# A change to a kernel

A Trainium2 kernel in Tile. Each change is traced through the code before it is run; then its result is given, and at the end why.

## The inputs

From the reference program:

~~~python
D_MODEL = 1024
BATCH = 1
SEQ = 256
DEPTH = 1
POOL_WINDOWS = (2, 4, 8, 16)
POOL_GROUPS = 4
POOL_GROUP_DIM = 128
POOL_WIDTH = POOL_GROUPS * POOL_GROUP_DIM
ATTN_HEADS = 8
ATTN_HEAD_DIM = 128
ATTN_WIDTH = ATTN_HEADS * ATTN_HEAD_DIM
KV_DIM = ATTN_HEAD_DIM
IDX_HEADS = 4
IDX_DIM = 64
TOPK_MAX = 256
Q_BLOCK = 128
N_BUCKETS = 32
MAX_DISTANCE = 128
N_MEM = 256
MEM_HEADS = 4
MEM_HEAD_DIM = 128
MEM_WIDTH = MEM_HEADS * MEM_HEAD_DIM
D_FF = -(-8 * D_MODEL // (3 * 256)) * 256
EPS = 1e-6
IN_SPLITS = (POOL_WIDTH, ATTN_WIDTH, KV_DIM, KV_DIM, IDX_HEADS * IDX_DIM, IDX_DIM, IDX_HEADS, D_MODEL, D_MODEL)
IN_WIDTH = sum(IN_SPLITS)
DEPTH_2 = 2
N_A_LAYERS = DEPTH_2 // 2
N_B_LAYERS = DEPTH_2 - N_A_LAYERS
DN_ALPHA = (2.0 * DEPTH_2) ** 0.25
DN_BETA = (8.0 * DEPTH_2) ** -0.25
LN_EPS = 1e-5
FFN_DIM = int(math.ceil(8 * D_MODEL / 3 / 256)) * 256
SGU_HIDDEN = 4 * D_MODEL
SGU_HALF = SGU_HIDDEN // 2
SGU_GROUPS = 8
SGU_GROUP_DIM = SGU_HALF // SGU_GROUPS
def setup_inputs(seed=0):
    out = dict(first_inputs(seed))
    for name, value in second_inputs(seed + 1).items():
        if name != "x":
            out[name + "_2"] = value
    return out
def setup_inputs(seed=0):
    import zlib
    import numpy as np
    out = dict(_drawn_inputs(seed))
    spreads = {}
    factors = {'norm_mix_post': 3.62,
     'pool_scale': 3.472,
     'norm_mem_pre': 4.209,
     'norm_mem_kv': 2.9,
     'norm_mem_post': 4.056,
     'norm_ffn_pre': 3.812,
     'norm_ffn_post': 16.072,
     'rel_table_2': 4.115,
     'sgu_ln_g_2': 8.0,
     'sgu_ln_b_2': 51.23,
     'sgu_b_s_2': 4.786,
     'cmp_b1_2': 24.293}
    for name, (base, spread) in spreads.items():
        noise = np.random.default_rng([zlib.crc32(name.encode()), seed]).standard_normal(out[name].shape)
        drawn = base * np.exp(spread * noise) if base else spread * noise
        out[name] = jnp.asarray(drawn.astype(out[name].dtype))
    for name, factor in factors.items():
        out[name] = (out[name] * factor).astype(out[name].dtype)
    return out
~~~

## The kernel

This version passes the check below. Parts that the changes do not touch are left out, as marked.

~~~python
from contextlib import ExitStack
import numpy as np
import concourse.bass as bass
import concourse.tile as tile
from concourse import mybir
from concourse._compat import with_exitstack
F32 = mybir.dt.float32
F32R = mybir.dt.float32r
BF = mybir.dt.bfloat16
I32 = mybir.dt.int32
AF = mybir.ActivationFunctionType
ALU = mybir.AluOpType
AX = mybir.AxisListType
P = 128
DN = 4.0 ** 0.25
NEG = -1e30
RB = 3
NG4 = 38
NG2 = 7
def shape_constants():
    c = {}
    c["ident"] = np.eye(P)
# ... lines 23 to 25 left out
    c["tril"] = (t[None, :] <= t[:, None]).astype(np.float64)
    tt = np.arange(256)
    i = np.arange(16) - 1
    mc = np.where((tt[:, None] >= 16 * i[None, :] + 31) & (i[None, :] >= 0), 0.0, NEG)
    c["cmask"] = mc.reshape(2, P, 16).transpose(1, 0, 2).reshape(P, 32)
    c["rvalid"] = (tt >= 31).astype(np.float64).reshape(2, P).T
    c["hrow"] = (np.arange(P)[:, None] // 16 == np.arange(8)[None, :]).astype(np.float64)
    d = np.maximum(255 - np.arange(384), 0)
# ... lines 34 to 54 left out
    for k, v in c.items():
        off[k] = (o, v.shape[1])
        cols.append(np.asarray(v, np.float32))
        o += v.shape[1]
    return np.ascontiguousarray(np.concatenate(cols, 1)), off
CONSTS, COFF = shape_constants()
class Stream:
    def __init__(self, nc, raw_tile, piece_tile, specs, order):
        self.nc, self.raw_tile, self.piece_tile = nc, raw_tile, piece_tile
        self.specs, self.order = specs, order
        self.plist = [(c, i) for c, k in enumerate(order) for i in range(specs[k]["np"])]
        self.raw, self.ready = {}, {}
        self.n_dma = self.n_split = self.n_use = self.n_free = 0
        self.depth = 4
    def load(self, n):
        while self.n_dma < min(n, len(self.order)):
            c = self.n_dma
            sp = self.specs[self.order[c]]
            t = self.raw_tile()
            K, W = sp["K"], sp["W"]
            v = t[:, :K * W].rearrange("p (k w) -> p k w", k=K)
            if "pad" in sp:
                self.nc.gpsimd.memset(t[:, :K * W], 0.0)
                v_in = v[:, :, :sp["pad"]]
            else:
                v_in = v
            self.nc.sync.dma_start(v_in, sp["src"])
            self.raw[c] = v
            self.n_dma += 1
    def split(self):
        c, i = self.plist[self.n_split]
        self.load(c + 1)
        sp = self.specs[self.order[c]]
        raw, K, W, n = self.raw[c], sp["K"], sp["W"], sp["np"]
        if sp["mode"] == "c":
            k, w = K, W // n
            v = raw[:, :, i * w:(i + 1) * w]
        else:
            k, w = K // n, W
            v = raw[:, i * k:(i + 1) * k, :]
        hi, lo = [self.piece_tile()[:, :k * w].rearrange("p (k w) -> p k w", k=k) for _ in range(2)]
        self.nc.scalar.activation(hi, v, AF.Copy)
        self.nc.vector.tensor_tensor(lo, v, hi, op=ALU.subtract)
        self.ready[c, i] = (hi, lo)
        self.n_split += 1
        if self.n_split == len(self.plist) or self.plist[self.n_split][0] != c:
            self.load(c + 1 + RB)
    def use(self, key, i):
        while self.n_split <= self.n_use:
            self.split()
        c, j = self.plist[self.n_use]
        assert (self.order[c], j) == (key, i), ((self.order[c], j), (key, i))
        self.n_use += 1
        return self.ready.pop((c, j))
    def free(self, n=1, pump=2):
        self.n_free += n
        self.pump(pump)
    def pump(self, n=99):
        while n > 0 and self.n_split < len(self.plist) and self.n_split - self.n_free < self.depth:
            self.split()
            n -= 1
@with_exitstack
def block_pair_kernel(ctx, tc, A, out, order, stop=None):
    nc = tc.nc
    ctx.enter_context(tc.manual_schedule())
    sb = ctx.enter_context(tc.tile_pool(name="sb", bufs=1))
    pp = ctx.enter_context(tc.tile_pool(name="pp", bufs=1, space=bass.MemoryType.PSUM))
    dr = ctx.enter_context(tc.tile_pool(name="dr", bufs=1, space=bass.MemoryType.DRAM))
    def g4(shape, dt=F32, name="g4"):
        return sb.tile(shape, dt, name=name, tag="g4", bufs=NG4)
    def g2(shape, dt=F32, name="g2"):
        return sb.tile(shape, dt, name=name, tag="g2", bufs=NG2)
    def sm(shape, dt=F32, name="sm"):
        return sb.tile(shape, dt, name=name, tag="sm", bufs=16)
    def wps(shape, name="wps"):
        return pp.tile(shape, F32, name=name, tag="wps", bufs=4)
    def aps(shape, name="acc"):
        return pp.tile(shape, F32, name=name, tag="acc", bufs=2)
    mm = nc.tensor.matmul
    act = nc.scalar.activation
    tt = nc.vector.tensor_tensor
    ts = nc.vector.tensor_scalar
    stt = nc.vector.scalar_tensor_tensor
    cp = nc.vector.tensor_copy
    specs = {}
    def kview(ap):
        return ap.rearrange("(k p) c -> p k c", p=P)
    def wA(name, ap, c0, c1, W=256):
        r = kview(ap)
        for j, c in enumerate(range(c0, c1, W)):
            specs[name, j] = dict(src=r[:, :, c:c + W], K=r.shape[1], W=W, np=2, mode="c")
    def wB(name, ap):
        r = kview(ap)
        for j in range(r.shape[1] // 2):
            specs[name, j] = dict(src=r[:, 2 * j:2 * j + 2, :], K=2, W=1024, np=2, mode="k")
    def wN(name, ap, c0, W):
        r = kview(ap)
        k = 2048 // W
        for j in range(8 // k):
            specs[name, j] = dict(src=r[:, j * k:(j + 1) * k, c0:c0 + W], K=k, W=W, np=2, mode="k")
    def w_ffn(g, u, d, wg, wu, g0, u0, wd):
        wA(g, wg, g0, g0 + 2816)
        wA(u, wu, u0, u0 + 2816)
        for n in (g, u):
            for j in range(2):
                specs[n, j]["mode"] = "k"
        wB(d, wd)
# ... lines 162 to 194 left out
    specs["ng", 0] = dict(src=kview(w_qg)[:, :, 1024:1072], K=8, W=128, np=1, mode="c", pad=48)
    wB("no", A["nsa_w_o_2"][0])
    st = Stream(nc, lambda: sb.tile([P, 2048], F32, name="raw", tag="raw", bufs=RB),
                lambda: g4([P, 1024], F32R, name="wp"), specs, order)
    def bcast(ap, n=1024, name="row"):
        t = g4([P, n], name=name)
        nc.gpsimd.dma_start(t, bass.AP(tensor=ap.tensor, offset=ap.offset, ap=[[0, P], [1, n]]))
        return t
# ... lines 203 to 206 left out
    cst = sb.tile([P, ncst], F32, name="cst")
    nc.scalar.dma_start(cst[:, :P], A["consts"][:, :P])
    def C(name):
        o, n = COFF[name]
        return cst[:, o:o + n]
# ... lines 212 to 216 left out
    for e in (1e-6, 1e-5, 4e-5):
        eps[e] = sb.tile([P, 1], F32, name=f"eps{len(eps)}")
        nc.gpsimd.memset(eps[e], e)
    identb = sb.tile([P, P], BF, name="identb")
    nc.gpsimd.tensor_copy(identb, ident)
    def rstd_begin(var, e, mul=1.0):
        s = sm([P, 1], name="sd")
        act(s, var, AF.Sqrt, bias=eps[e], scale=mul)
        v = sm([P, 1], name="nv")
        ts(v, var, -0.5 * mul, -0.5 * e, op0=ALU.mult, op1=ALU.add)
        return s, v
    def rstd_end(sv):
        s, v = sv
        r = sm([P, 1], name="r")
        nc.vector.reciprocal(r, s)
        stt(v, r, r, v, op0=ALU.mult, op1=ALU.mult)
        stt(r, v, 1.5, r, op0=ALU.add, op1=ALU.mult)
        return r
    def rstd(var, e, mul=1.0):
        return rstd_end(rstd_begin(var, e, mul))
    def junk(dt=BF):
        return sb.tile([P, 1024], dt, name="junk", tag="junk", bufs=1)
    def split_store(hi, lo, src, scale=None):
        if scale is None:
            act(hi, src, AF.Copy)
            tt(lo, src, hi, op=ALU.subtract)
        else:
            act(hi, src, AF.Copy, scale=scale)
            stt(lo, src, scale, hi, op0=ALU.mult, op1=ALU.subtract)
    def new_T(nk=8):
        return [[g4([P, 4, 256], F32R, name="T") for _ in range(nk // 4)] for _ in range(2)]
    def to_T(src, X, a):
        s = (slice(None), slice(None), slice(a * P, (a + 1) * P))
        for q in range(2):
            p = wps([P, 4, P], name="tp")
            for j in range(4):
                k = 4 * q + j
                nc.tensor.transpose(p[:, j], src[:, k * P:(k + 1) * P], ident)
            split_store(X[0][q][s], X[1][q][s], p)
    def mmA(o, W, X, c=0):
        hi, lo = W
        K = hi.shape[1]
        s = slice(c * P, (c + 1) * P)
        for k in range(K):
            xh, xl = X[0][k // 4][:, k % 4, :], X[1][k // 4][:, k % 4, :]
            mm(o, hi[:, k, s], xh, start=(k == 0), stop=False)
            mm(o, hi[:, k, s], xl, start=False, stop=False)
            mm(o, lo[:, k, s], xh, start=False, stop=(k == K - 1))
    def mmB(o, X, k, a, W, kk, n0, n1, first, last):
        hi, lo = W
        s = slice(a * P, (a + 1) * P)
        xh, xl = X[0][k // 4][:, k % 4, s], X[1][k // 4][:, k % 4, s]
        mm(o, xh, hi[:, kk, n0:n1], start=first, stop=False)
        mm(o, xh, lo[:, kk, n0:n1], start=False, stop=False)
        mm(o, xl, hi[:, kk, n0:n1], start=False, stop=last)
    def chunkA(key, X, evac, pump=2):
        p = wps([P, 2, 256], name="pA")
        for i in range(2):
            mmA(p[:, i, :], st.use(key, i), X)
            if i == 0:
                st.free(1, pump)
        evac(p)
        st.free(1, pump)
    def natA(keys, X, evac, keep, a, n, hook=None, at=6, pump=0):
        np = 0
        for key, psum, c0 in keys:
            k = i = 0
            while k < 8:
                if np == at and hook is not None:
                    hook()
                if a == 0:
                    keep[key, i] = st.use((key[0], key[1] + i // 2), i % 2)
                W = keep[key, i]
                for kk in range(W[0].shape[1]):
                    mmB(psum[:, c0:c0 + n], X, k, a, W, kk, 0, n, k == 0, k == 7)
                    k += 1
                if a == 1:
# ... lines 294 to 297 left out
    def outB(name, nch, Xof, chain, before=None, lead=3, mid=None, hooks=None, pump=2, end=None):
        hooks = dict(hooks or {})
        if mid is not None:
            hooks[1, 1, 2 * lead - 2] = mid
        def hook(*at):
            if at in hooks:
                hooks[at]()
        acc = [aps([P, 1024]) for _ in range(2)]
        def part(a, j, i, W, ns):
            X, k0 = Xof(j)
            first, last = j == 0 and i == 0, j == nch - 1 and i == 1
            if end is not None and a == 1 and j == nch - lead - 1 and i == 1:
                last = True
            for n in ns:
                mmB(acc[a][:, n * 512:(n + 1) * 512], X, k0 + i, a, W, 0, n * 512, (n + 1) * 512, first, last)
        for j in range(nch):
            if before is not None:
                before(j)
            if j < nch - lead:
                for i in range(2):
                    W = st.use((name, j), i)
                    for a in range(2):
                        part(a, j, i, W, (0, 1))
                    st.free(1, pump)
        tail = [(j, i) for j in range(nch - lead, nch) for i in range(2)]
        Ws = {}
        for n in range(2):
            for t, (j, i) in enumerate(tail):
                hook(0, n, t)
                if n == 0:
                    Ws[j, i] = st.use((name, j), i)
                part(0, j, i, Ws[j, i], (n,))
        chain(0, acc[0])
        if end is not None:
            for n in range(4):
                p = wps([P, 256], name="pe")
                for t, (j, i) in enumerate(tail):
                    X, k0 = Xof(j)
                    mmB(p, X, k0 + i, 1, Ws[j, i], 0, n * 256, (n + 1) * 256, t == 0, t == len(tail) - 1)
                end(n, acc[1], p)
            return acc
        for n in range(2):
            for t, (j, i) in enumerate(tail):
                hook(1, n, t)
                part(1, j, i, Ws[j, i], (n,))
                if n == 1:
                    st.free(1, pump=0)
        return acc
    HC = [slice(0, 512), slice(512, 1024)]
    def sumsq(y, parts):
        s2 = sm([P, 2], name="ss")
        n = 1024 // parts
        for i in range(parts):
            act(junk()[:, :n], y[:, i * n:(i + 1) * n], AF.Square, accum_out=s2[:, i:i + 1])
        if parts == 1:
            return s2[:, 0:1]
        s = sm([P, 1], name="s1")
        tt(s, s2[:, 0:1], s2[:, 1:2], op=ALU.add)
        return s
    def rms_pre(xs, row):
        r = rstd(sumsq(xs, 2), 1e-6, 1.0 / 1024)
        h = g4([P, 1024], name="hn")
        for c in HC:
            stt(h[:, c], xs[:, c], r, row[:, c], op0=ALU.mult, op1=ALU.mult)
        return h
    def rms_post(y, xo, xn, row, between=None):
        s = sumsq(y, 1)
        for c in HC:
            tt(xn[:, c], y[:, c], row[:, c], op=ALU.mult)
        sv = rstd_begin(s, 1e-6, 1.0 / 1024)
        if between is not None:
            between()
        r = rstd_end(sv)
        for c in HC:
            stt(xn[:, c], xn[:, c], r, xo[:, c], op0=ALU.mult, op1=ALU.add)
    def ln_post(y, ho, hn, rg, rb, alpha, e):
        bs = sm([P, 2, 6], name="bs")
        for c in HC:
            stt(hn[:, c], ho[:, c], alpha, y[:, c], op0=ALU.mult, op1=ALU.add)
        for i, c in enumerate(HC):
            nc.vector.bn_stats(bs[:, i], hn[:, c])
        ln_apply(bs, hn, rg, rb, e)
    def ln_apply(bs, hn, rg, rb, e):
        mv = sm([P, 2], name="mv")
        nc.vector.bn_aggr(mv, bs)
        sv = rstd_begin(mv[:, 1:2], e)
        for c in HC:
            stt(hn[:, c], hn[:, c], mv[:, 0:1], rg[:, c], op0=ALU.subtract, op1=ALU.mult)
        r = rstd_end(sv)
        for c in HC:
            stt(hn[:, c], hn[:, c], r, rb[:, c], op0=ALU.mult, op1=ALU.add)
    def ln_end(ho, hn, rg, rb, alpha, e):
        got = []
        def end(n, y, p):
            if n == 0:
                got.extend([sm([P, 4, 6], name="be"), g4([P, 1024], name="hn")])
                hn[1] = got[1]
                for c in HC:
                    stt(got[1][:, c], ho[1][:, c], alpha, y[:, c], op0=ALU.mult, op1=ALU.add)
            c = slice(n * 256, (n + 1) * 256)
            tt(got[1][:, c], got[1][:, c], p, op=ALU.add)
            nc.vector.bn_stats(got[0][:, n], got[1][:, c])
            if n == 3:
                ln_apply(*got, rg, rb, e)
        return end
    def finish(t):
        for a in range(2):
            for c, eng in zip(HC, (nc.sync, nc.scalar)):
                eng.dma_start(out[0, a * P:(a + 1) * P, c], t[a][:, c])
    def table(f):
        nc.scalar.preload_act_table(f)
    def ffn(X, chain1, T1, ng, nu, nd, chain, mid=None, end=None):
        Z = {}
        keep = {}
        pg = {}
        zn = {}
        def nat(a, hook=None):
            pg[a] = [wps([P, 512], name="pn") for _ in range(2)]
            keys = [((n, j), pg[a][s], 256 * j) for j in range(2) for s, n in enumerate((ng, nu))]
            def evac():
                z = g2([P, 512], name="fs")
                act(z, pg[a][0], AF.Silu)
                tt(z, z, pg[a][1], op=ALU.mult)
                zn[a] = z
            natA(keys, X, evac, keep, a, 256, hook, pump=1)
        Z01 = []
        def zT(a):
            if a == 0:
                Z01.extend(g4([P, 4, 256], F32R, name="Z01") for _ in range(2))
            p = wps([P, 4, P], name="tz")
            for k in range(4):
                nc.tensor.transpose(p[:, k], zn[a][:, k * P:(k + 1) * P], ident)
            s = (slice(None), slice(None), slice(a * P, (a + 1) * P))
            split_store(Z01[0][s], Z01[1][s], p)
        def gate_up(j, hook=None):
            ps = []
            for n in (ng, nu):
                if n == nu and hook is not None:
                    hook()
                p = wps([P, 2, 256], name="pf")
                for i in range(2):
                    mmA(p[:, i, :], st.use((n, j), i), X)
                    st.free()
                ps.append(p)
            s = g2([P, 2, 256], name="fs")
            act(s, ps[0], AF.Silu)
            tt(s, s, ps[1], op=ALU.mult)
            zh = g2([P, 2, 256], F32R, name="zh")
            zl = g2([P, 2, 256], F32R, name="zl")
            act(zh, s, AF.Copy)
            tt(zl, s, zh, op=ALU.subtract)
            Z[j] = ([zh], [zl]), 0
        def before(j):
            if j == 0:
                chain1()
                table(AF.Silu)
                st.pump(3)
                nat(0, T1)
                st.pump(1)
                nat(1)
                zT(0)
                gate_up(2, lambda: zT(1))
                for i in range(2):
                    Z[i] = ([Z01[0]], [Z01[1]]), 2 * i
            elif 2 <= j < 10:
                gate_up(j + 1)
        def chain0(a, acc):
            table(AF.Sqrt)
            chain(a, acc)
        return outB(nd, 11, lambda j: Z[j], chain0, before, mid=mid, end=end)
    X0 = new_T()
    h = [None, None]
    table(AF.Sqrt)
    h[0] = rms_pre(x[0], row_pre)
    st.pump(1)
    to_T(h[0], X0, 0)
    st.pump(1)
    nc.scalar.dma_start(cst[:, P:], A["consts"][:, P:ncst])
    flip = sb.tile([P, P], F32R, name="flip")
    nc.gpsimd.tensor_copy(flip, C("flip"))
    h[1] = rms_pre(x[1], row_pre)
    keep = {}
    pu = [wps([P, 512], name="pu") for _ in range(2)]
    un = [g2([P, 512], name="un") for _ in range(2)]
    st.pump(2)
    natA([(("u", 0), pu[0], 0)], X0, lambda: act(un[0], pu[0], AF.Copy), keep, 0, 512)
    to_T(h[1], X0, 1)
    st.depth = 8
# ... lines 486 to 490 left out
    def load_table(tab, H, tag):
        tb = sb.tile([32, H], F32, name="tb" + tag)
        nc.gpsimd.dma_start(tb, tab)
        return tb
    def toeplitz(tb, H, tag):
        p = wps([P, 384], name="pv")
        mm(p[:H], tb, C("onehot")[:32, :], start=True, stop=True)
        full = g2([16, 384], name="vf" + tag)
        v = g4([16, 2, 384], F32R, name="v" + tag)
        cp(full[:H], p[:H])
        nc.vector.memset(full[:H, 256:384], NEG)
        cp(v[:H, 0], full[:H])
        tt(v[:H, 1], full[:H], v[:H, 0], op=ALU.subtract)
        d = dr.tile([H, 2, 384], F32, name="d" + tag)
        nc.gpsimd.dma_start(d, v[:H].bitcast(F32))
        return d
    def load_toeplitz(d, h0, nh):
        t = []
        for s in range(2):
            H = g4([P, nh, 256], F32R, name="H")
            nc.gpsimd.dma_start(H, bass.AP(tensor=d.tensor, offset=d.offset + (h0 * 2 + s) * 384,
                                           ap=[[1, P], [768, nh], [1, 256]]))
            t.append(H)
        return t
    tab2 = load_table(A["rel_table_2"], 16, "2")
    dtab1 = toeplitz(load_table(A["rel_bias_table"], 8, "1"), 8, "1")
    H1 = [load_toeplitz(dtab1, 4 * i, 4) for i in range(2)]
    kT = sb.tile([P, 256], F32, name="kT")
    vnat = sb.tile([P, 2, P], F32, name="vnat")
    vT = g2([P, 256], name="vT")
    def ev_kv(p):
        act(kT, p[:, 0], AF.Copy)
        cp(vT, p[:, 1])
# ... lines 524 to 527 left out
    W = st.use(("kw", 0), 0)
# ... lines 529 to 537 left out
    wsb = sb.tile([P, 2, 4], F32, name="wsb")
    def scores(a):
# ... lines 540 to 543 left out
        R = g4([P, 4, nk], name="R")
# ... lines 545 to 548 left out
        for hd in range(1, 4):
            stt(cur, R[:, hd], wsb[:, a, hd:hd + 1], cur, op0=ALU.mult, op1=ALU.add)
        stt(cur, C("causal")[:, 256 - nk:], 1e8, cur, op0=ALU.mult, op1=ALU.add)
        return s
    def topk(sc, rounds):
        for r in rounds:
            m8 = [sm([P, 8], name="m8") for _ in range(2)]
            for a in range(2):
                nc.vector.max(m8[a], sc[a][:, r % 2, :P * (a + 1)])
            for a in range(2):
                nk = P * (a + 1)
                nc.vector.match_replace(out=sc[a][:, (r + 1) % 2, :nk], in_to_replace=m8[a],
                                        in_values=sc[a][:, r % 2, :nk], imm_value=-3e38)
    def select(a, s):
        nk = P * (a + 1)
        mb = sb.tile([P, 256], BF, name="mb", tag="mb", bufs=2)
        ts(mb[:, :nk], s[:, 0, :nk], -3e38, NEG, op0=ALU.not_equal, op1=ALU.mult)
        masks[a] = mb
    qT = [g4([P, 4, 256], name="qT") for _ in range(2)]
    def do_q(j):
        chunkA(("q", j), X0, lambda p: act(qT[j // 2][:, 2 * (j % 2):2 * (j % 2) + 2, :], p, AF.Copy,
                                           scale=128.0 ** -0.5))
# ... lines 571 to 577 left out
    prow = sb.tile([4, P], F32, name="prow")
    nc.gpsimd.dma_start(prow, A["pool_scale"].rearrange("(g p) -> g p", p=P))
    psc = sb.tile([P, 4], F32, name="psc")
    sgp = [g4([P, 4, 256], name="sgp") for _ in range(2)]
    sga = [g4([P, 4, 256], name="sga") for _ in range(2)]
    def do_gate(n, t, j):
        chunkA((n, j), X0, lambda p: act(t[j // 2][:, 2 * (j % 2):2 * (j % 2) + 2, :], p, AF.Sigmoid))
# ... lines 585 to 605 left out
    U = {}
# ... lines 607 to 619 left out
    def f_mix():
        U["MX"] = new_T(4)
        MX = U["MX"]
        for i in range(2):
            p = wps([P, 2, 256], name="pmx")
            for j in range(2):
                g = 2 * i + j
                mm(p[:, j, :], pwt[:, g, :], U["pT"][:, g, :], start=True, stop=True)
            for j in range(2):
                g = 2 * i + j
                split_store(MX[0][0][:, g, :], MX[1][0][:, g, :], p[:, j, :], scale=psc[:, g:g + 1])
    def f_pp(j, i):
        W = st.use(("pp", j), i)
        p = wps([P, 2, 256], name="pA")
        for c in range(2):
            mmA(p[:, c, :], W, U["MX"], c)
        t = sgp[j][:, 2 * i:2 * i + 2, :]
        tt(t, t, p, op=ALU.mult)
        st.free()
    AT = new_T()
    LG, PN = {}, {}
    def logits(a, hg):
        nk = P * (a + 1)
        L = aps([P, 4, nk], name="lg")
# ... lines 644 to 653 left out
    def softmax_max(L, n):
        nm = sm([P, n], name="nm")
        nc.vector.tensor_reduce(nm, L, axis=AX.X, op=ALU.max, negate=True)
        return nm
    def softmax_exp(L, n, Pt, nm):
        ssum = sm([P, n], name="ssum")
        for i in range(n):
            act(Pt[:, i, :], L[:, i, :], AF.Exp, bias=nm[:, i:i + 1], accum_out=ssum[:, i:i + 1])
        return ssum
    def softmax_scale(n, Pt, ssum, gate=None):
        rr = sm([P, n], name="rr")
        nc.vector.reciprocal(rr, ssum)
        if gate is not None:
            tt(rr.rearrange("p (h b) -> p h b", b=2), rr.rearrange("p (h b) -> p h b", b=2), gate, op=ALU.mult)
        w = Pt.shape[-1]
        if w == P:
            tt(Pt, Pt, rr[:, :, None].to_broadcast([P, n, w]), op=ALU.mult)
        else:
            for i in range(n):
                ts(Pt[:, i, :], Pt[:, i, :], rr[:, i:i + 1], None, op0=ALU.mult)
    def softmax_rows(L, n, Pt):
        softmax_scale(n, Pt, softmax_exp(L, n, Pt, softmax_max(L, n)))
    def soft(a, hg):
        Pt = g4([P, 4, P * (a + 1)], name="P")
        softmax_rows(LG.pop((a, hg)), 4, Pt)
        PN[a, hg] = Pt
    PTs = {}
    def pt(a, hg):
        Pt = PN.pop((a, hg))
        PT = g4([P, a + 1, 4, P], name="PT")
        for s in range(a + 1):
            q = wps([P, 4, P], name="tP")
            for hd in range(4):
                nc.tensor.transpose(q[:, hd], Pt[:, hd, s * P:(s + 1) * P], ident)
            if s == 0:
                cp(PT[:, s], q)
            else:
                act(PT[:, s], q, AF.Copy)
        PTs[a, hg] = PT
    def pv(a, hg):
        PT = PTs.pop((a, hg))
        o = wps([P, 4, P], name="po")
        for s in range(a + 1):
            mm(o, vnat[:, s, :], PT[:, s], start=(s == 0), stop=(s == a))
        sl = (slice(None), slice(None), slice(a * P, (a + 1) * P))
        split_store(AT[0][hg][sl], AT[1][hg][sl], o)
    logits(0, 0)
# ... lines 701 to 732 left out
    M = new_T()
    XM = new_T()
    hm = [None, None]
    for j in range(4):
        def ev(p, j=j):
            s = g2([P, 2, 256], name="mg")
            sl = (slice(None), slice(2 * (j % 2), 2 * (j % 2) + 2), slice(None))
            tt(s, sga[j // 2][sl], p, op=ALU.mult)
            tt(s, s, sgp[j // 2][sl], op=ALU.add)
            act(M[0][j // 2][sl], s, AF.Copy)
            tt(M[1][j // 2][sl], s, M[0][j // 2][sl], op=ALU.subtract)
        if j == 0:
            for a in range(2):
# ... lines 746 to 750 left out
    row_mpre = bcast(A["norm_mem_pre"])
    x1 = [g4([P, 1024], name="x1") for _ in range(2)]
    h = [None, None]
    def chain_m(a, acc):
        rms_post(acc, x[a], x1[a], row_post, lambda: st.pump(1))
        if a == 1:
            do_mk(0)
        else:
            st.pump(1)
        h[a] = rms_pre(x1[a], row_mpre)
    st.depth = 11
    hooks = {at: lambda: st.pump(1) for at in ((0, 0, 1), (0, 1, 1), (1, 0, 1), (1, 1, 1))}
    acc = outB("wo", 4, lambda j: (M, 2 * j), chain_m, lead=2, hooks=hooks, pump=1)
    st.pump(0)
    kmT = g4([P, 4, 256], name="kmT")
    def do_mk(j):
        chunkA(("mk", j), XM, lambda p: act(kmT[:, 2 * j:2 * j + 2, :], p, AF.Copy), pump=j)
    chain_m(1, acc[1])
    do_mk(1)
    X1 = new_T()
    table(AF.Exp)
    qmT = g4([P, 4, 256], name="qmT")
    vm = g4([P, 2, 512], name="vm")
    pvm = aps([P, 2, 512], name="pvm")
    def do_mv(j, i, W, pump):
        for kk in range(2):
            k = 4 * j + 2 * i + kk
            for a in range(2):
                mmB(pvm[:, a], XM, k, a, W, kk, 0, 512, k == 0, k == 7)
        st.free(1, pump)
    to_T(h[0], X1, 0)
    for i in range(2):
        do_mv(0, i, st.use(("mv", 0), i), 1)
    do_mv(1, 0, st.use(("mv", 1), 0), 0)
    W_mv = st.use(("mv", 1), 1)
    to_T(h[1], X1, 1)
    if stop == "x1":
        return finish(x1)
    for j in range(2):
        chunkA(("mq", j), X1, lambda p: act(qmT[:, 2 * j:2 * j + 2, :], p, AF.Copy, scale=128.0 ** -0.5), pump=3 * (1 - j))
    PM, SS = [], []
    def scale_m(a):
        for i in range(2):
            softmax_scale(2, PM[a][:, 2 * i:2 * i + 2], SS[a][i])
    LM = []
    for a in range(2):
        LM.append([wps([P, 2, 256], name="lm") for _ in range(2)])
        for hd in range(4):
            mm(LM[a][hd // 2][:, hd % 2, :], qmT[:, hd, a * P:(a + 1) * P], kmT[:, hd, :], start=True, stop=True)
    def soft_m(a):
        PM.append(g4([P, 4, 256], name="PM"))
        M2 = [softmax_max(t, 2) for t in LM[a]]
        SS.append([softmax_exp(LM[a][i], 2, PM[a][:, 2 * i:2 * i + 2], M2[i]) for i in range(2)])
    soft_m(0)
    do_mv(1, 1, W_mv, 0)
    scale_m(0)
# ... lines 807 to 809 left out
    OM = new_T(4)
    row_post = bcast(A["norm_mem_post"])
    row_fpre = bcast(A["norm_ffn_pre"])
    PT = {}
    def T_m(a):
        PT[a] = g4([P, 2, 4, P], name="PT")
        for s in range(2):
            q = wps([P, 4, P], name="tP")
            for hd in range(4):
                nc.tensor.transpose(q[:, hd], PM[a][:, hd, s * P:(s + 1) * P], ident)
            cp(PT[a][:, s], q)
    def pv_m(a):
        o = wps([P, 4, P], name="po")
        for hd in range(4):
            for s in range(2):
                mm(o[:, hd], vm[:, s, hd * P:(hd + 1) * P], PT[a][:, s, hd], start=(s == 0), stop=(s == 1))
        sl = (slice(None), slice(None), slice(a * P, (a + 1) * P))
        split_store(OM[0][0][sl], OM[1][0][sl], o)
    x2 = [g4([P, 1024], name="x2") for _ in range(2)]
    X = new_T()
    h = [None, None]
    def chain_f(a, acc):
        rms_post(acc, x1[a], x2[a], row_post, (lambda: pv_m(1)) if a == 0 else (lambda: st.pump(1)))
        st.pump(1)
        h[a] = rms_pre(x2[a], row_fpre)
    hooks = {(0, 1, 1): lambda: T_m(1)}
    for at in ((0, 1, 2), (1, 0, 0), (1, 0, 2), (1, 1, 0), (1, 1, 2)):
        hooks[at] = lambda: st.pump(1)
    T_m(0)
    scale_m(1)
    pv_m(0)
    table(AF.Sqrt)
    st.pump(2)
    Xf = X
    acc = outB("mo", 2, lambda j: (OM, 2 * j), chain_f, lead=2, hooks=hooks)
    to_T(h[0], X, 0)
    if stop == "x2":
        chain_f(1, acc[1])
        return finish(x2)
    st.depth = 13
    row_post2 = bcast(A["norm_ffn_post"])
    x3 = [g4([P, 1024], name="x3") for _ in range(2)]
    X = new_T()
    acc2 = ffn(Xf, lambda: chain_f(1, acc[1]), lambda: to_T(h[1], Xf, 1), "fg", "fu", "fd",
               lambda a, y: rms_post(y, x2[a], x3[a], row_post2), mid=lambda: to_T(x3[0], X, 0))
    if stop == "x3":
        rms_post(acc2[1], x2[1], x3[1], row_post2)
        return finish(x3)
    def rows(l, i):
        return bcast(A["ln_g_2"][l, i]), bcast(A["ln_b_2"][l, i])
    class LateT(list):
        def make(self):
            self.extend(new_T())
            return self
    def ln_chain(h, hn, rw, alpha, e):
        def f(a, y):
            hn[a] = g4([P, 1024], name="hn")
            ln_post(y, h[a], hn[a], rw[0], rw[1], alpha, e)
        return f
    def block_ffn(hin, X, chain1, l, f, i, last=False):
        rw = rows(l, i)
        hn = [None, None]
        ch = ln_chain(hin, hn, rw, 2 * DN, 4e-5)
        Xn = None if last else LateT()
        acc = ffn(X, chain1, lambda: to_T(hin[1], X, 1), f"g{l}{f}", f"u{l}{f}", f"d{l}{f}", ch,
                  mid=None if last else lambda: to_T(hn[0], Xn.make(), 0),
                  end=ln_end(hin, hn, *rw, 2 * DN, 4e-5) if last else None)
        return hn, Xn, None if last else lambda: ch(1, acc[1])
    hn, X, c1 = block_ffn(x3, X, lambda: rms_post(acc2[1], x2[1], x3[1], row_post2), 0, 0, 0)
    if stop == "f0":
        c1()
        return finish(hn)
    hs = hn
    c1()
    table(AF.Gelu)
    st.depth = 8
    V = [[g4([P, 1024], name="V") for _ in range(2)] for _ in range(2)]
    bst = [sb.tile([P, 4, 6], F32, name="bst", tag="bst", bufs=2) for _ in range(2)]
    def sv_evac(a, c, ps):
        vs = V[a][c // 2][:, 512 * (c % 2):512 * (c % 2) + 512]
        act(vs, ps, AF.Gelu)
        nc.vector.bn_stats(bst[a][:, c], vs)
    keep = {}
    for a in range(2):
        ps = [wps([P, 512], name="psv") for _ in range(2)]
        def ev(a=a, ps=ps):
            for c in range(2):
                sv_evac(a, c, ps[c])
        natA([((f"sv{c}", 0), ps[c], 0) for c in range(2)], X, ev, keep, a, 512,
             (lambda: to_T(hs[1], X, 1)) if a == 0 else None, pump=1)
    st.pump(2)
    wsr = g4([P, 8, P], name="wsr")
    nc.gpsimd.dma_start(wsr, A["sgu_w_s_2"][0].rearrange("g t s -> t g s"))
    tt(wsr, wsr, C("tril")[:, None, :].to_broadcast([P, 8, P]), op=ALU.mult)
    sg_g = [bcast(A["sgu_ln_g_2"][0, 1024 * i:1024 * (i + 1)]) for i in range(2)]
    sg_b = [bcast(A["sgu_ln_b_2"][0, 1024 * i:1024 * (i + 1)]) for i in range(2)]
    for c in range(2, 4):
        ps = [wps([P, 512], name="psv") for _ in range(2)]
        for j in range(2):
            for i in range(2):
                W = st.use((f"sv{c}", j), i)
                for kk in range(2):
                    k = 4 * j + 2 * i + kk
                    for a in range(2):
                        mmB(ps[a], X, k, a, W, kk, 0, 512, k == 0, k == 7)
                st.free()
        for a in range(2):
            sv_evac(a, c, ps[a])
    WT = g4([P, 8, P], name="WT")
# ... lines 919 to 923 left out
    UT = [g4([P, 4, 256], name="UT") for _ in range(4)]
    def do_su(j):
        chunkA(("su", j), X, lambda p: act(UT[j // 2][:, 2 * (j % 2):2 * (j % 2) + 2, :], p, AF.Gelu))
    mvs = []
    for a in range(2):
        mv = sm([P, 2], name="mv")
        nc.vector.bn_aggr(mv, bst[a])
        mvs.append((mv, rstd(mv[:, 1:2], 1e-5)))
    table(AF.Gelu)
    bsr = bcast(A["sgu_b_s_2"]).rearrange("p (g t) -> p g t", g=8)
    for a in range(2):
        mv, r = mvs[a]
        for hf in range(2):
            stt(V[a][hf], V[a][hf], mv[:, 0:1], sg_g[hf], op0=ALU.subtract, op1=ALU.mult)
            stt(V[a][hf], V[a][hf], r, sg_b[hf], op0=ALU.mult, op1=ALU.add)
            do_su(2 * a + hf)
    for j in range(4, 7):
        do_su(j)
    Z = {}
    def mixing(g):
# ... lines 944 to 948 left out
        s = g2([P, 4, P], name="sx")
        tt(s, p.rearrange("p i n t -> p (i n) t"), bsr[:, g:g + 1, :].to_broadcast([P, 4, P]), op=ALU.add)
        u = UT[g // 2][:, 2 * (g % 2):2 * (g % 2) + 2, :]
        s2 = s.rearrange("p (i n) t -> p i (n t)", i=2)
        tt(s2, s2, u, op=ALU.mult)
        zh = g2([P, 2, 256], F32R, name="zh")
        zl = g2([P, 2, 256], F32R, name="zl")
        st.pump(1)
        act(zh, s2, AF.Copy)
        tt(zl, s2, zh, op=ALU.subtract)
        Z[g] = ([zh], [zl]), 0
    def before_so(j):
        st.depth = (8, 9, 10, 11, 12, 12, 12, 13)[j]
        if j < 6:
            mixing(j + 2)
        if j == 7:
            table(AF.Sqrt)
    mixing(0)
    do_su(7)
    mixing(1)
    rw = rows(0, 1)
    hn = [None, None]
    ch_s = ln_chain(hs, hn, rw, DN, 1e-5)
    X = LateT()
    hooks = {at: lambda: st.pump(1) for at in ((0, 0, 1), (0, 0, 4), (0, 1, 1), (0, 1, 4), (1, 0, 5), (1, 1, 2))}
    acc = outB("so", 8, lambda j: Z[j], ch_s, before_so, mid=lambda: to_T(hn[0], X.make(), 0), hooks=hooks, pump=1)
    if stop == "sg":
        ch_s(1, acc[1])
        return finish(hn)
    st.depth = 13
    hn, XK, c1 = block_ffn(hn, X, lambda: ch_s(1, acc[1]), 0, 1, 2)
    if stop == "f1":
        c1()
        return finish(hn)
    st.depth = 11
    hn, X, c1 = block_ffn(hn, XK, c1, 1, 0, 0)
    if stop == "g0":
        c1()
        return finish(hn)
    st.depth = 4
    hs = hn
    c1()
    table(AF.Gelu)
    pes = sb.tile([32, P], F32, name="pes")
    nc.gpsimd.dma_start(pes, A["cmp_pe_2"].rearrange("c (j r) d -> (c j) (r d)", r=2))
    q = wps([P, 32], name="tpe")
    nc.tensor.transpose(q, pes, ident[:32, :32])
    peT = sb.tile([P, 2, 16], F32, name="peT")
    cp(peT.rearrange("p c j -> p (c j)"), q)
    flat = []
    for c, n in enumerate(("kc", "vc")):
        Ft = g4([P, 4, 256], name="Ft")
        fl = g4([P, 16, 4, 16], name="fl")
        nc.gpsimd.memset(fl[:, :, :, 0:1], 0.0)
        def ev(p, Ft=Ft):
            act(Ft[0:64, 0::2, :], p[0:64], AF.Copy)
            act(Ft[0:64, 1::2, :], p[64:128], AF.Copy)
            act(Ft[64:128, 0::2, 0:255], p[0:64, :, 1:256], AF.Copy)
            act(Ft[64:128, 1::2, 0:255], p[64:128, :, 1:256], AF.Copy)
        chunkA((n, 0), XK, ev)
        flat.append((Ft, fl))
    to_T(hs[1], X, 1)
    W1 = {}
# ... lines 1012 to 1023 left out
    for c in range(2):
        Ft, fl = flat[c]
        for g in range(4):
            fv = Ft[:, g, 0:256].rearrange("p (i t) -> p t i", t=16)
            for r in range(2):
                tt(fl[:, 8 * r:8 * r + 8, g, 1:16], fv[:, 0:16:2, r:r + 15],
                   peT[:, c, 8 * r:8 * r + 8, None].to_broadcast([P, 8, 15]), op=ALU.add)
    KS = [[g4([P, 2, 2, 256], F32R, name="KS") for _ in range(2)] for _ in range(2)]
    def ev_ks(p, b):
        parts = [(par, gg, s) for gg in range(2) for par in range(2) for s in range(2)]
        for par, gg, s in parts:
            act(KS[0][gg][s * 64:(s + 1) * 64, par, b, :], p[par * 64:(par + 1) * 64, gg], AF.Copy)
        for par, gg, s in parts:
            sl = (slice(s * 64, (s + 1) * 64), par, b)
            tt(KS[1][gg][sl], p[par * 64:(par + 1) * 64, gg], KS[0][gg][sl], op=ALU.subtract)
    chunkA(("ks", 0), XK, lambda p: ev_ks(p, 0))
    chunkA(("kn", 0), XK, lambda p: ev_ks(p, 1))
# ... lines 1041 to 1045 left out
    hid = g2([P, 256], name="hid")
    tt(hid, ph, b1r, op=ALU.add)
    act(hid, hid, AF.Gelu)
    table(AF.Sigmoid)
    W = st.use(("ng", 0), 0)
# ... lines 1051 to 1055 left out
    QS = {}
    def do_nq(j):
        T = g4([P, 4, 256], F32R, name="QS")
        QS[j] = T
        def ev(p):
            src = [p[par * 64:(par + 1) * 64] for par in range(2)]
            for par in range(2):
                act(T[0:64, par::2, :], src[par], AF.Copy, scale=0.125)
            for par in range(2):
                stt(T[64:128, par::2, :], src[par], 0.125, T[0:64, par::2, :], op0=ALU.mult, op1=ALU.subtract)
        chunkA(("nq", j), X, ev)
    do_nq(0)
# ... lines 1068 to 1070 left out
    G = sb.tile([P, 2, 16, 3], F32, name="G")
# ... lines 1072 to 1074 left out
    def do_vn(b):
        n = ("vs", "vn")[b]
        p = [wps([P, 256], name="pvn") for _ in range(2)]
        for i in range(2):
            W = st.use((n, 0), i)
            for kk in range(4):
                k = 4 * i + kk
                for a in range(2):
                    mmB(p[a], XK, k, a, W, kk, 0, 256, k == 0, k == 7)
            st.free()
        act(Vn[:, 0, b, :], p[0], AF.Copy)
        cp(Vn[:, 1, b, :], p[1])
    PcT = g2([P, 2, 256], name="PcT")
    HN = {}
    def load_H(g):
        HN[g] = load_toeplitz(dtab2, 4 * g, 4)
    def q_of(hd, a):
        return QS[hd // 4][:, hd % 4, a * P:(a + 1) * P]
    PCS = {}
# ... lines 1094 to 1127 left out
    def cmp_T(hh):
        q = wps([P, 2, P], name="tc")
        for a in range(2):
            nc.tensor.transpose(q[:, a], PCS[hh][:, 8 * a:8 * a + 8, :].rearrange("p h i -> p (h i)"), ident)
        cp(PcT[:, hh, :], q.rearrange("p a t -> p (a t)"))
    OT = new_T()
    PT0, PT1 = {}, {}
    PU = {}
    def unit(n):
# ... lines 1137 to 1141 left out
        L = aps([P, nh, 2, nk], name="ln")
# ... lines 1143 to 1149 left out
        L = L.rearrange("p h b k -> p (h b) k")
        PU[n] = L, softmax_max(L, nh * 2), G[:, a, h0:h0 + nh, 1:3], nh * 2, nk
    def unit_exp(n):
        L, nm, gate, m, nk = PU[n]
        Pt = g4([P, m, nk], name="Pn")
        PU[n] = Pt, softmax_exp(L, m, Pt, nm), gate, m
    def unit_scale(n):
        Pt, ssum, gate, m = PU[n]
        softmax_scale(m, Pt, ssum, gate=gate)
    def unit_T(n):
# ... lines 1160 to 1166 left out
        for b in range(2):
            q = wps([P, 2, 2, P], name="tN")
            if a == 0:
# ... lines 1170 to 1172 left out
                dst = PT0[g][:, b]
            else:
                pr = u - 1
                for s in range(2):
# ... lines 1177 to 1180 left out
    def pvn(g, a):
# ... lines 1182 to 1185 left out
        for b in range(2):
            for s in range(a + 1):
                for par in range(2):
                    rhs = PT0[g][:, b, par] if a == 0 else PT1[g][b][:, s, par]
                    mm(o[par * 64:(par + 1) * 64], Vn[:, s, b, g * 64:(g + 1) * 64], rhs, start=False,
                       stop=(b == 1 and s == a))
        sl = (slice(None), slice(2 * (g % 2), 2 * (g % 2) + 2), slice(a * P, (a + 1) * P))
        split_store(OT[0][g // 2][sl], OT[1][g // 2][sl], o)
    q = wps([P, 2, P], name="th")
# ... lines 1195 to 1201 left out
    KC = sb.tile([P, 4, 2, 16], F32R, name="KC")
# ... lines 1203 to 1206 left out
    for s in range(2):
        sl = slice(s * 64, (s + 1) * 64)
        act(KC[sl, :, 0], p3, AF.Copy)
    for s in range(2):
        sl = slice(s * 64, (s + 1) * 64)
        tt(KC[sl, :, 1], p3, KC[sl, :, 0], op=ALU.subtract)
    p = wps([64, 64], name="pvc")
    for k in range(2):
        mm(p, hidT[:, k, 64:128], w2s[:, 1, k, :], start=(k == 0), stop=(k == 1))
    vcs = sb.tile([64, 64], F32, name="vcs")
# ... lines 1217 to 1219 left out
    VB = g4([P, 8, P], name="VB")
# ... lines 1221 to 1252 left out
        if n in (2, 4, 6, 8):
            st.pump(1)
    table(AF.Sqrt)
    st.depth = 12
    rw = rows(1, 1)
    hn = [None, None]
    ch_n = ln_chain(hs, hn, rw, DN, 1e-5)
    X = LateT()
    def no_1():
        unit_scale(11)
        unit_T(10)
    def no_2():
        pvn(3, 0)
        unit_T(11)
    hooks = {(0, 0, 2): no_1, (0, 0, 6): no_2, (0, 1, 0): lambda: pvn(3, 1)}
    for at in ((0, 1, 1), (0, 1, 3), (0, 1, 5), (1, 0, 6), (1, 1, 2)):
        hooks[at] = lambda: st.pump(1)
    acc = outB("no", 4, lambda j: (OT, 2 * j), ch_n, mid=lambda: to_T(hn[0], X.make(), 0), lead=4, hooks=hooks)
    if stop == "ns":
        ch_n(1, acc[1])
        return finish(hn)
    st.depth = 13
    hn, _, _ = block_ffn(hn, X, lambda: ch_n(1, acc[1]), 1, 1, 2, last=True)
    return finish(hn)
_INS = ['x', 'mem', 'norm_mix_pre', 'norm_mix_post', 'w_in', 'pool_w', 'pool_scale', 'w_proj_pool', 'w_proj_attn',
        'rel_bias_table', 'w_out', 'norm_mem_pre', 'norm_mem_kv', 'norm_mem_post', 'w_q_mem', 'w_kv_mem', 'w_o_mem',
        'norm_ffn_pre', 'norm_ffn_post', 'w_gate_up', 'w_down', 'rel_table_2', 'ln_g_2', 'ln_b_2', 'ffn_w1_2',
        'ffn_w3_2', 'ffn_w2_2', 'sgu_w_in_2', 'sgu_ln_g_2', 'sgu_ln_b_2', 'sgu_w_s_2', 'sgu_b_s_2', 'sgu_w_out_2',
        'kv_w_2', 'cmp_pe_2', 'cmp_w1_2', 'cmp_b1_2', 'cmp_w2_2', 'nsa_w_qg_2', 'nsa_w_o_2']
def ffn_order(g, u, d):
    o = [(n, j) for j in range(3) for n in (g, u)] + [(d, 0), (d, 1)]
    for j in range(2, 8):
        o += [(g, j + 1), (u, j + 1), (d, j)]
    return o + [(g, 9), (u, 9), (g, 10), (u, 10), (d, 8), (d, 9), (d, 10)]
ORDER = ([("u", 0), ("u", 1), ("qi", 0), ("kw", 0), ("kv", 0)] + [("gp", j) for j in range(4)]
         + [("ga", 0), ("ga", 1)] + [("q", j) for j in range(4)] + [("pp", 0), ("pp", 1), ("ga", 2), ("ga", 3)] + [("pa", j) for j in range(4)]
         + [("wo", j) for j in range(4)] + [("mk", 0), ("mk", 1), ("mv", 0), ("mv", 1), ("mq", 0), ("mq", 1)]
         + [("mo", 0), ("mo", 1)] + ffn_order("fg", "fu", "fd") + ffn_order("g00", "u00", "d00")
         + [(f"sv{c}", j) for c in range(4) for j in range(2)] + [("su", j) for j in range(8)]
         + [("so", j) for j in range(8)] + ffn_order("g01", "u01", "d01") + ffn_order("g10", "u10", "d10")
         + [("kc", 0), ("vc", 0), ("ks", 0), ("kn", 0), ("ng", 0), ("nq", 0), ("nq", 1), ("vs", 0), ("vn", 0),
            ("nq", 2), ("nq", 3)]
         + [("no", j) for j in range(4)] + ffn_order("g11", "u11", "d11"))
def kernel(**inputs):
    import concourse.bacc as _bacc
    from concourse.bass_utils import run_bass_kernel_spmd as _run
    nc = _bacc.Bacc("TRN2", target_bir_lowering=False, num_devices=1)
    arrays, args = {}, {}
    for name in _INS + ["consts"]:
        a = CONSTS if name == "consts" else np.ascontiguousarray(inputs[name])
        arrays[f"in_{name}_dram"] = a
        args[name] = nc.dram_tensor(f"in_{name}_dram", a.shape, mybir.dt.from_np(a.dtype), kind="ExternalInput").ap()
    out = nc.dram_tensor("out_0_dram", (1, 256, 1024), F32, kind="ExternalOutput").ap()
    with tile.TileContext(nc) as tc:
        block_pair_kernel(tc, args, out, order=ORDER)
    r = _run(nc, [arrays], core_ids=[0])
    return r.results[0]["out_0_dram"]
~~~

## The check

Each version is built for the chip and then run in the instruction-level simulator with its race detector on. The run must end, and the outputs must be finite and agree with the reference within bounds. A version can fail by a data race, a semaphore race, a deadlock, NaN or inf, wrong values, a read of memory that it has not written, or a refusal by the build. The simulator fills memory that was never written with NaN and refuses most reads of bytes that still belong to an earlier tile. Tile gives a tile its slot at its first write; tiles of one tag take their slots in the order in which the code first writes them, while other ready work may be reordered; a deadlock over slots is found when the kernel is built. The race detector takes semaphore waits and drains, with what follows from them, as order. Queue order serves between TensorE's matmuls and transposes, except in the row-tile case below; on another engine it does not order a compute instruction's write after an earlier compute instruction's read, whatever the distance. It also counts as data races, when nothing orders them, two engines on one PSUM bank and 32-partition quadrant, reads included; two matmuls from different row tiles of one tiling mode into one bank and quadrant; and two Pool instructions in which different Q7 cores both read or both write the same 16 partitions, the cores being counted from each operand's start partition. A wait on an engine's compute instruction covers its earlier compute instructions. Most reads of SBUF or PSUM bytes last written under another tensor's name are refused, padding included.

## Change 1, to the kernel above

~~~diff
--- before.py
+++ after.py
@@ -327,14 +327,16 @@
                 if n == 0:
                     Ws[j, i] = st.use((name, j), i)
                 part(0, j, i, Ws[j, i], (n,))
+        if end is not None:
+            end(0, 0, acc[1])
         chain(0, acc[0])
         if end is not None:
-            for n in range(4):
-                p = wps([P, 256], name="pe")
+            for n0, n1 in ((0, 512), (512, 768), (768, 1024)):
+                p = wps([P, n1 - n0], name="pe")
                 for t, (j, i) in enumerate(tail):
                     X, k0 = Xof(j)
-                    mmB(p, X, k0 + i, 1, Ws[j, i], 0, n * 256, (n + 1) * 256, t == 0, t == len(tail) - 1)
-                end(n, acc[1], p)
+                    mmB(p, X, k0 + i, 1, Ws[j, i], 0, n0, n1, t == 0, t == len(tail) - 1)
+                end(n0, n1, p)
             return acc
         for n in range(2):
             for t, (j, i) in enumerate(tail):
@@ -388,17 +390,18 @@
             stt(hn[:, c], hn[:, c], r, rb[:, c], op0=ALU.mult, op1=ALU.add)
     def ln_end(ho, hn, rg, rb, alpha, e):
         got = []
-        def end(n, y, p):
-            if n == 0:
-                got.extend([sm([P, 4, 6], name="be"), g4([P, 1024], name="hn")])
-                hn[1] = got[1]
+        def end(n0, n1, p):
+            if n1 == 0:
+                hn[1] = g4([P, 1024], name="hn")
+                got.append(sb.tile([P, 4, 6], F32, name="be"))
                 for c in HC:
-                    stt(got[1][:, c], ho[1][:, c], alpha, y[:, c], op0=ALU.mult, op1=ALU.add)
-            c = slice(n * 256, (n + 1) * 256)
-            tt(got[1][:, c], got[1][:, c], p, op=ALU.add)
-            nc.vector.bn_stats(got[0][:, n], got[1][:, c])
-            if n == 3:
-                ln_apply(*got, rg, rb, e)
+                    stt(hn[1][:, c], ho[1][:, c], alpha, p[:, c], op0=ALU.mult, op1=ALU.add)
+                return
+            tt(hn[1][:, n0:n1], hn[1][:, n0:n1], p, op=ALU.add)
+            for n in range(n0, n1, 256):
+                nc.vector.bn_stats(got[0][:, n // 256], hn[1][:, n:n + 256])
+            if n1 == 1024:
+                ln_apply(got[0], hn[1], rg, rb, e)
         return end
     def finish(t):
         for a in range(2):
@@ -464,7 +467,7 @@
         def chain0(a, acc):
             table(AF.Sqrt)
             chain(a, acc)
-        return outB(nd, 11, lambda j: Z[j], chain0, before, mid=mid, end=end)
+        return outB(nd, 11, lambda j: Z[j], chain0, before, mid=mid, end=end, lead=3 if end is None else 4)
     X0 = new_T()
     h = [None, None]
     table(AF.Sqrt)
@@ -1279,11 +1282,11 @@
         'norm_ffn_pre', 'norm_ffn_post', 'w_gate_up', 'w_down', 'rel_table_2', 'ln_g_2', 'ln_b_2', 'ffn_w1_2',
         'ffn_w3_2', 'ffn_w2_2', 'sgu_w_in_2', 'sgu_ln_g_2', 'sgu_ln_b_2', 'sgu_w_s_2', 'sgu_b_s_2', 'sgu_w_out_2',
         'kv_w_2', 'cmp_pe_2', 'cmp_w1_2', 'cmp_b1_2', 'cmp_w2_2', 'nsa_w_qg_2', 'nsa_w_o_2']
-def ffn_order(g, u, d):
+def ffn_order(g, u, d, lead=3):
     o = [(n, j) for j in range(3) for n in (g, u)] + [(d, 0), (d, 1)]
-    for j in range(2, 8):
-        o += [(g, j + 1), (u, j + 1), (d, j)]
-    return o + [(g, 9), (u, 9), (g, 10), (u, 10), (d, 8), (d, 9), (d, 10)]
+    for j in range(2, 10):
+        o += [(g, j + 1), (u, j + 1)] + ([(d, j)] if j < 11 - lead else [])
+    return o + [(d, j) for j in range(11 - lead, 11)]
 ORDER = ([("u", 0), ("u", 1), ("qi", 0), ("kw", 0), ("kv", 0)] + [("gp", j) for j in range(4)]
          + [("ga", 0), ("ga", 1)] + [("q", j) for j in range(4)] + [("pp", 0), ("pp", 1), ("ga", 2), ("ga", 3)] + [("pa", j) for j in range(4)]
          + [("wo", j) for j in range(4)] + [("mk", 0), ("mk", 1), ("mv", 0), ("mv", 1), ("mq", 0), ("mq", 1)]
@@ -1292,7 +1295,7 @@
          + [("so", j) for j in range(8)] + ffn_order("g01", "u01", "d01") + ffn_order("g10", "u10", "d10")
          + [("kc", 0), ("vc", 0), ("ks", 0), ("kn", 0), ("ng", 0), ("nq", 0), ("nq", 1), ("vs", 0), ("vn", 0),
             ("nq", 2), ("nq", 3)]
-         + [("no", j) for j in range(4)] + ffn_order("g11", "u11", "d11"))
+         + [("no", j) for j in range(4)] + ffn_order("g11", "u11", "d11", 4))
 def kernel(**inputs):
     import concourse.bacc as _bacc
     from concourse.bass_utils import run_bass_kernel_spmd as _run
~~~

### Trace

1. The diff, hunk by hunk.
   - `outB`, end path: `end(0, 0, acc[1])` now precedes `chain(0, acc[0])`. The column pieces become (0,512), (512,768), (768,1024). Touches tag `wps` (4 banks), tag `acc`, and the tail weights.
   - `ln_end`: `hn[1]` (tag `g4`) and `be` (its own tag, 1 buffer, formerly tag `sm`) are made in the call with `n1 == 0`. Slices are given by `n0:n1`.
   - `ffn`: `lead=4` when `end` is given. Touches the lifetime of `Z` (tag `g2`) and of the tail weights (tag `g4`).
   - `ffn_order` and `ORDER`: a `lead` parameter, and 4 for the `g11/u11/d11` block.

2. `acc[1]` read. `part` sets `last = True` at `j == nch - lead - 1`, that is 11 - 4 - 1 = 6, `i == 1`. The main loop runs while `j < 7`, so chunk 6 is the last one written to `acc[1]`. Can the earlier read see an unfinished sum? Its group is closed at (6, 1), and the tail before the call writes only `acc[0]` through `part(0, ...)`. Each accumulator is [P,1024] fp32, two banks of its own, so Vector on `acc[1]` and TensorE on `acc[0]` do not meet in a bank. The semaphore on the tile dependency orders the read after matmul (6, 1). Closed.

3. Column pieces. `wps([P, 512])` is 2048 bytes, exactly one bank; the Trainium skill's PSUM page limits a matmul output to one bank of 512 fp32. The outputs of the 256-wide ones fill half a bank. Each piece starts with `t == 0` and stops with `t == len(tail) - 1` = 7, one open group per bank. Closed.

4. `ln_end` indices. The zero call fills all of `hn[1]` in two halves from `ho[1]` and `acc[1]`. Piece (0,512) gives `n` = 0, 256, so statistics slots 0 and 1. Piece (512,768) gives slot 2, and (768,1024) slot 3. All four are written before `ln_apply`, which runs when `n1 == 1024`. The list passed as `hn` is the same one that `block_ffn` returns, so `finish(hn)` sees `hn[1]`. `ho[1]` is written by `chain1` in `before(0)`. Each vector operation keeps one PSUM input. The `be` tile is 96 bytes per partition before padding, small. Closed.

5. Weight order. Uses in the last block: g0,u0,g1,u1,g2,u2, d0, d1; then for j = 2, `gate_up(3)` and d2; for j = 6, `gate_up(7)` and d6; for j = 7, 8, 9 only `gate_up(8)`, `gate_up(9)`, `gate_up(10)`; then d7 to d10. `ffn_order(..., 4)` lists (g3,u3,d2), up to (g7,u7,d6), then g8,u8,g9,u9,g10,u10, then d7, d8, d9, d10. They agree, so the assertion in `use` holds. With the default 3, j = 8 and 9 add no d, and the list equals the old one. Closed.

6. Tag `g4` in the tail. Does holding more weight pieces exhaust 38 slots? The tail has 8 pieces of two tiles, 16 slots. Beside them are `hin` 2, the rows 2, `hn` 2, and at most `X` 4, in all 26. Earlier the stream is held to `depth` 13 pairs, 26 slots, the same as before the change. `Z01` is read by d0 and d1, still in the main loop. Closed.

7. Tag `g2`. `gate_up(j)` writes `s`, `zh`, `zl`, each from `g2`, and `NG2 = 7` is not altered. Each [P,2,256] tile takes a whole slot. How many must live together?
   - First trips: `gate_up(3)` at j = 2. `Z[2]` holds 2, and the new `s`, `zh`, `zl` hold 3, in all 5. After d2, `Z[2]` is free.
   - Middle, j = 6: `gate_up(7)` beside `Z[6]`, 5 slots. d6 releases `Z[6]`. `Z[7]` stays, because d7 is now in the tail.
   - j = 7: `Z[7]` 2, plus `s`, `zh`, `zl` of 8, in all 5; `s` is then released, leaving 4.
   - j = 8: 4 plus 3 is 7, all slots used; `s` is released, leaving 6 for `Z[7]`, `Z[8]`, `Z[9]`.
   - j = 9: `gate_up(10)` writes `s`, the 7th slot. `zh` needs an 8th and `zl` a 9th.

8. The same count for lead 3: at j = 9 only `Z[8]` and `Z[9]` are held, 4, plus 3 is 7. That fits exactly and agrees with the passing constant.

9. Can a slot come free for `zh` of chunk 10? `s` is read by `act(zh, s, AF.Copy)` and by `tt(zl, s, zh, ...)`, so it is released only after both `zh` and `zl` exist. `Z[7]` is read by `part(0, 7, ...)` for n = 0 and n = 1, and again by the `mmB(p, X, k0 + i, 1, ...)` calls of the end pieces, which come after `chain(0, acc[0])`. The first of the later readings, n = 1 at t = 0, follows in TensorE order n = 0 at t = 6 and 7, which read `Z[10]`. `Z[8]` and `Z[9]` have the same readers.

10. So `zh` of chunk 10 waits for a release of `Z[7]`, and that release waits for matmuls placed behind ones that read `zh` of chunk 10. Could reordering open it? The kernel enters `tc.manual_schedule()`, and the skill's TensorE page states that matmuls run in program order once issued. The last end piece for `Z[7]` is also issued after `chain(0, acc[0])`, which needs the complete `acc[0]`, hence `Z[10]`. The cycle is a real wait on data as the code is written.

11. Weighing. The accumulator read, the pieces, the statistics, the weight order and the `g4` tag all close. The `g2` tag does not: 9 tiles are demanded at once against 7 slots, on every schedule that keeps the written order. It lies in the last block, before any run, and a slot deadlock is found at build time. The forecast is a deadlock over the `g2` slots at `gate_up(10)` of the last feed-forward block.

Verdict before the run: it deadlocks (chance of passing: 3 in 100).

### Result

The version deadlocked.

~~~text
DeadlockException: Deadlock detected!
Tile zh_14728 (needed by I-14730, InstActivation from kernel.py::450) is waiting for a slot of tag 'g2' of pool 'sb' (bufs=7); all of that tag's slots are held by fs_14725, zh_14349, zh_14506, zh_14623, zl_14350, zl_14507, zl_14624.
If the tiles on a line above must be live at the same time, raise bufs= for their tag or give some of them another tag.
  line 1309, in kernel: with tile.TileContext(nc) as tc:
~~~

## Trying a fix

Steps 7 to 10 found this: `zh_14728` is chunk 10's `zh`, `fs_14725` its `s`, and the other six holders are the pairs of chunks 7 to 9. Chunk 7's pair, held since `lead=4`, can share one `g4` slot, which adds no SBUF.

~~~diff
--- before.py
+++ after.py
@@ -446,6 +446,10 @@
             act(s, ps[0], AF.Silu)
             tt(s, s, ps[1], op=ALU.mult)
-            zh = g2([P, 2, 256], F32R, name="zh")
-            zl = g2([P, 2, 256], F32R, name="zl")
+            if end is not None and j == 7:
+                zz = g4([P, 2, 2, 256], F32R, name="zz")
+                zh, zl = zz[:, 0], zz[:, 1]
+            else:
+                zh = g2([P, 2, 256], F32R, name="zh")
+                zl = g2([P, 2, 256], F32R, name="zl")
             act(zh, s, AF.Copy)
             tt(zl, s, zh, op=ALU.subtract)
~~~

At `gate_up(10)` tag `g2` now holds four tiles of chunks 8 and 9 plus `s`, `zh`, `zl`: 7 of 7. Tag `g4` at `gate_up(7)` holds at most 26 weight tiles, 2 of `hin`, 2 rows, 4 of `X` and `zz`: 35 of 38; the two `hn` tiles make 37 at worst. Both views of `zz` are fully written before use. The remaining risks are the small separate `be` tile in SBUF and a fault hidden by the build deadlock; both look slight. Chance of passing: 88 in 100.

The patched version passed the check.

The pass confirms that one pair fewer in `g2` ends the wait, and that `g4` and SBUF have room for `zz` and `be`; it was not run on a chip. The patch cures the fault for the check, adds no order of its own and keeps `lead=4`. It gives up one `g4` slot of slack.

## Why change 1 failed

The rule is that of the check: a tile needs a slot of its tag at its first write, and a slot comes free only after the last use of its tile. Before the change, chunk 7's down projection ran in the main loop, ahead of `gate_up(10)`, so its `Z` pair was released in time. That order kept the demand at exactly the 7 slots of `NG2 = 7`, with none to spare. With `lead=4` chunk 7's down projection comes after `gate_up(10)`, its pair is still held there, and the demand is 9.

On a chip. The build stops while the instructions are being ordered, so no program exists and nothing reaches a chip.

The trace in hindsight. Steps 7 to 9 decided it: the count trip by trip, the exact fit of the old lead, and the late readers of `Z[7]`. Step 8's 4 + 3 = 7 is also what the patched version reaches with chunk 7's pair in `g4`. It keeps the early `end(0, 0, acc[1])`, the 512-wide piece, the separate `be` tile, `lead=4` and the new order, and passes, which bears out steps 2 to 6 as far as the check goes. The last sentence of step 10 claims too much. That step named `tc.manual_schedule()`, whose effect is not printed, and called the cycle a wait on data. By data alone no read of `Z[7]` needs `Z[10]`: in each accumulation of the tail the matmuls of chunk 7 come first, and the end pieces do not read what `chain(0, acc[0])` makes. What closes the cycle is the written order of the TensorE work, as steps 9 and 11 say.

To carry over. When a change moves a chunk from a loop into a later tail, recount the tiles of each tag that its operands hold at the last trip, including the temporaries made in that trip, against the tag's `bufs`.
